# A change to a kernel

A Trainium2 kernel in raw Bass. Each change is traced through the code before it is run; then its result is given, and at the end why.

## The inputs

From the reference program:

~~~python
D_MODEL = 1024
BATCH = 1
SEQ = 256
DEPTH = 2
CHUNK = 64
BRANCH_W = 512
N_BRANCH = 3
EPS = 1e-6
SG_BLOCK = 128
SG_GROUPS = 4
SG_GROUP_W = BRANCH_W // SG_GROUPS
MLA_HEADS = 8
MLA_NOPE = 64
MLA_ROPE = 32
MLA_QK = MLA_NOPE + MLA_ROPE
MLA_V = 64
MLA_Q_RANK = 256
MLA_KV_RANK = 128
ROPE_THETA = 10000.0
Q_BLOCK = 128
GLA_HEADS = 4
GLA_DK = 64
GLA_DV = 128
GLA_GATE_RANK = 16
GLA_TAU = 16.0
SPLITS = (BRANCH_W, BRANCH_W, BRANCH_W,
          MLA_Q_RANK, MLA_KV_RANK, MLA_ROPE, MLA_HEADS * MLA_V,
          GLA_HEADS * GLA_DK, GLA_HEADS * GLA_DK, GLA_HEADS * GLA_DV,
          GLA_GATE_RANK, GLA_HEADS * GLA_DV,
          N_BRANCH * D_MODEL)
IN_COLS = sum(SPLITS)
DEPTH_2 = 1
HEAD_DIM = 64
GRID_W = 64
N_MEM = 256
NA_HEADS = 6
NA_WIN_ROWS = 8
NA_WIN_COLS = 16
ML_HEADS = 4
ML_CHUNK = 64
GDN_HEADS = 6
GDN_CHUNK = 64
CONV_K = 5
N_DIR = 2
XA_HEADS = 4
XA_HEAD_DIM = D_MODEL // XA_HEADS
D_FF = 4 * D_MODEL
NA_WIDTH = NA_HEADS * HEAD_DIM
def setup_inputs(seed=0):
    out = dict(first_inputs(seed))
    for name, value in second_inputs(seed + 1).items():
        if name != "x":
            out[name + "_2"] = value
    return out
def setup_inputs(seed=0):
    import zlib
    import numpy as np
    out = dict(_drawn_inputs(seed))
    spreads = {}
    factors = {'sg_ln_g': 8.0,
     'sg_ln_b': 8.0,
     'sg_b': 7.864,
     'mla_cq_g': 8.0,
     'mla_ckv_g': 8.0,
     'mla_q_g': 8.0,
     'mla_k_g': 8.0,
     'gla_o_g': 5.069,
     'norm_mix_w_2': 3.162,
     'na_rel_bias_2': 8.0,
     'ml_i_bias_2': 64.0,
     'ml_norm_w_2': 28.445,
     'gdn_norm_w_2': 8.0,
     'norm_xa_w_2': 8.0,
     'norm_mem_w_2': 8.0,
     'norm_ffn_w_2': 11.812,
     'norm_out_w_2': 8.13}
    for name, (base, spread) in spreads.items():
        noise = np.random.default_rng([zlib.crc32(name.encode()), seed]).standard_normal(out[name].shape)
        drawn = base * np.exp(spread * noise) if base else spread * noise
        out[name] = jnp.asarray(drawn.astype(out[name].dtype))
    for name, factor in factors.items():
        out[name] = (out[name] * factor).astype(out[name].dtype)
    return out
~~~

## The kernel

This version passes the check below. Parts that the changes do not touch are left out, as marked.

~~~python
from contextlib import ExitStack
import numpy as np
import concourse.bass as bass
from concourse import mybir
from concourse.alu_op_type import AluOpType as ALU
F32 = mybir.dt.float32
F32R = mybir.dt.float32r
I32 = mybir.dt.int32
I8 = mybir.dt.int8
ACT = mybir.ActivationFunctionType
X = mybir.AxisListType.X
P = 128
S = 256
T = S // P
# ... lines 15 to 18 left out
NEG = -1e30
RSQRT_GUESS = 0x5F3759DF
DEPTH = 2
# ... lines 22 to 33 left out
NGATE = 6
# ... lines 35 to 42 left out
NH, HD, GW = 6, 64, 64
MLH = 4
# ... lines 45 to 55 left out
CHUNKS = 4
CHUNK_W = KD // CHUNKS * 528
RAW, RING_HI = 6, 4
LAYER_CHUNKS = CHUNKS * (len(SLOTS1) + NGATE + 3 + 2)
# ... lines 60 to 66 left out
def build(nc, A, out):
    ctx = ExitStack()
    with ctx:
# ... lines 70 to 73 left out
        def ev(name):
            if name not in sems:
                sems[name] = ctx.enter_context(nc.semaphore(name))
            return sems[name]
        def done(eng, ins, name):
            if isinstance(name, tuple):
                sem, value = name
            else:
                made[name] = made.get(name, 0) + 1
                sem, value = ev(name), made[name]
            ins.then_inc(sem, 1)
            eng.wait_ge(sem, value)
        xT = sb("xT", [P, KD, S])
        xn = sb("xn", [P, T * D])
        hT = sb("hT", [P, 2, KD, S], F32R)
        ring = sb("ring", [P, RAW, CHUNK_W])
        ring_lo = nc.alloc_sbuf_tensor_at("ring_lo", [P, RAW, CHUNK_W], F32R, offset=nc.sbuf_base - 4 * RAW * CHUNK_W)
        ring_hi = sb("ring_hi", [P, RING_HI, CHUNK_W], F32R)
        proj_all = sb("proj", [P, T * COL_GATE])
        arena = sb("arena", [P, ARENA_W])
        arena_r = nc.alloc_sbuf_tensor_at("arena_r", [P, ARENA_W], F32R, offset=nc.sbuf_base - 4 * ARENA_W)
        tiny = sb("tiny", [P, 544])
        ident = sb("ident", [P, P])
        blk = sb("blk", [P, P])
        causal = sb("causal", [P, 2, P])
        ones = sb("ones", [P, P])
        sel = sb("sel", [MLH, MLH, CH])
        cols = sb("cols", [P, R_END])
        rin = sb("rin", [P, 32])
        rout = sb("rout", [P, 32])
        rtmp = sb("rtmp", [P, 32])
        ssq = sb("ssq", [P, 32])
        posi = sb("posi", [P, T], I32)
        posf = sb("posf", [P, T])
        freq = sb("freq", [P, HALF])
        trig = sb("trig", [P, 2, T, 2 * HALF])
        stat_all = sb("stat_all", [P, 24])
        smax = sb("smax", [P, 16])
        ssum = sb("ssum", [P, 16])
        stat = sb("stat", [P, T, 8])
        gdec = sb("gdec", [P, 4])
        level = sb("level", [P, 2, 6, CH], I8)
        own = sb("own", [P, 2, CH])
        own_eye = sb("own_eye", [P, CH])
        psum = ctx.enter_context(nc.psum_tensor("psum", [P, 8, BANK], F32))
        def at(where, off, *shape):
            n = int(np.prod(shape))
            ap = where[:, off:off + n]
            if len(shape) == 1:
                return ap
            names = "abcde"[:len(shape)]
            return ap.rearrange("p (%s) -> p %s" % (" ".join(names), " ".join(names)),
                                **dict(zip(names[1:], shape[1:])))
        proj = at(proj_all, 0, T, COL_GATE)
        gate = at(arena, 0, 3 * KD, S)
        RA, RB, RC, PB = 6144, 9216, 13312, 17408
        qk = at(arena, RA, T, 2 * MH, MQK)
        sc = at(arena, RA, 3, 1024)
        qkT = at(arena, RB, 2 * MH, S)
        pT = at(arena, RB, 3, MH, P)
        tmp = at(arena, RC, 3072)
        y0T = at(tmp, 1024, 4, S)
        mv = at(arena, RC + 3072, T, MH * NOPE)
        yT = at(arena_r, RB, 2, 2, 4, S)
        sgw = at(arena, PB, 4, P)
        sgwT = at(arena, PB + 512, 4, P)
        ln_g = at(arena, PB + 1024, 512)
        ln_b = at(arena, PB + 1536, 512)
        wuq = at(arena, PB + 2048, 2, MH * MQK)
        wukv = at(arena, PB + 3584, 1024)
        qk_g = at(arena, PB + 4608, 2, MQK)
        o_g = at(arena, PB + 4800, GDV)
        wgu = at(arena, PB + 4928, 256)
        rows = at(arena, PB + 5952, P)
# ... lines 148 to 154 stand in the diff
        gate_b = sb("gate_b", [P, 3 * KD * DEPTH])
        rx = sb("rx", [P, T])
        rx_more = sb("rx_more", [P, T])
        rx_row = sb("rx_row", [P, S])
        flag = sb("flag", [P, 1])
        ang, ang1, ang2 = at(arena, 0, T, HALF), at(arena, 0, T * HALF), at(arena, 64, T * HALF)
        cn = at(xn, 0, T, 384)
        cT = at(xn, 768, 3, S)
        glrT = at(xn, 0, S)
        gl_la = at(xn, 1024, T, 256)
        gl_b = at(xn, 1536, T, 256)
        gl_qk = at(arena, RA, T, 512)
        gl_ks = at(arena, RA + 1024, T, 256)
        gl_e = at(arena, RA + 1536, T, 256)
        gl_st = at(arena, RA + 2048, 3, 2, P)
        gl_e2 = at(xn, 512, T, 256)
        gl_qkT = at(arena, RB, 4, S)
        gl_att = at(arena, RB + 1024, T, 4, P)
        gl_o = at(arena, RC, T, 512)
        gl_sq = at(arena, RC + 1024, T, 512)
        proj2 = at(proj_all, 0, T, 2600)
        gd = at(proj_all, 5200, T, 1152)
        gd_th = at(arena, 6144, 9, S)
        nstrict = at(proj_all, 7504, 2, CH)
        first = at(proj_all, 7760, 2, 64)
        mirror = at(proj_all, 7888, P)
        gd_T = at(arena, 0, 6, S)
        gd_sq = at(arena, 1536, 24, HD)
        gd_kbT = at(arena, 1536, T, 2, 3, P)
        gd_x = at(arena, 1536, T, 2, 2, GNH // 2, CH)
        gd_u = at(arena, 1536, T, 2, GNH, HD)
        gd_kb = at(arena, 3072, T, 2, GNH, HD)
        gd_inv = at(arena, 4608, T, 2, GNH, CH)
        gd_invT = at(arena, 3072, T, 2, 2, GNH // 2, CH)
        gd_ao = at(xn, 0, T, D)[:, :, 0:GNH // 2 * 2 * CH].rearrange("p t (d h n) -> p t d h n", d=2, h=GNH // 2)
        gd_wk = at(arena, 3072, T, 2, 3, P)
        zt = at(arena, 4608, T, 384)
        gd_o = at(arena, 4608, T, 2, GNH, HD)
        gd_att = at(arena, 6144, T, 2, GNH, CH)
        gd_a = at(arena, 7680, T, 2, GNH, CH)
        gd_st = at(arena, 7680, 4, 2, 3, HD)
        gd_ks = at(arena, 9216, T, 2, GNH, HD)
        gd_kbe = proj2[:, :, 0:768].rearrange("p t (d h n) -> p t d h n", d=2, h=GNH)
        gd_vb = proj2[:, :, C_MLQ:C_MLQ + 768].rearrange("p t (d h n) -> p t d h n", d=2, h=GNH)
        gd_vn = at(arena, 15744, T, 2, GNH, HD)
        mem_sq = at(arena, 9216, D)
        na_T = at(arena, 10752, 6, S)
        na_s = [at(proj_all, 5200, 2, 3, S), at(arena, 10752, 2, 3, S)]
        na_raw = at(arena, 17280, T, NH, S)
        na_pT = at(arena, 17280, 24, P)
        ml_row = at(arena, 12288, 2, 2, S)
        ml_max = at(arena, 13312, 3, 2, S)
        ml_n = at(arena, 12288, T, 2, MLH, HD + 1)
        ml_c = at(arena, 13328, 2, 4, 2, HD + 1)
        ml_T = at(arena, 14848, 4, S)
        ml_k = at(arena, 15872, T, 2, MLH, HD)
        ml_p = at(arena, 20352, T, 2, MLH, CH)
        ml_v = at(arena, 21376, T, MLH, HD + 1)
        ot = at(arena, 21896, T, 256)
        conv = at(arena, 20352, 9, S)
        PC = 22656
        ml_w, gd_w = at(arena, PC, 256), at(arena, PC + 256, 384)
        if_b, dt_b, a_log = at(arena, PC + 640, 16), at(arena, PC + 656, 12), at(arena, PC + 668, 12)
        y2T = at(arena_r, 12288, 2, KD, S)
        xaT = at(arena_r, 0, 2, KD, S)
        y2 = at(xn, 0, T, D)
        ml_if = at(tiny, 64, T, 16)
        sp = at(tiny, 96, T, 20)
        spl = at(tiny, 136, T, 20)
        cum = at(tiny, 176, 80)
        ml_b, ml_bl = at(tiny, 176, T, 8), at(tiny, 192, T, 8)
        gd_c, gd_cl = at(tiny, 208, T, 12), at(tiny, 232, T, 12)
# ... lines 227 to 287 left out
        lo_at = {}
        def w_cols(w, c0, n, more=False):
            rows_ = KD // CHUNKS
            for c in range(CHUNKS):
                src = w[c * rows_ * P:(c + 1) * rows_ * P, c0:c0 + n].rearrange("(k p) n -> p k n", p=P)
                if more:
                    i = len(chunks) - CHUNKS + c
                    parts, k, width = chunks[i]
                    chunks[i] = (parts + [(width, n, src)], k, width + n)
                else:
                    chunks.append(([(0, n, src)], rows_, n))
# ... lines 299 to 308 left out
        for l in range(DEPTH):
# ... lines 310 to 339 left out
        def _(pe):
# ... lines 341 to 344 left out
            def take_chunk():
# ... lines 346 to 351 left out
                pe.wait_ge(ev("wlo_ready"), c + 1)
# ... lines 353 to 501 left out
            for l in range(DEPTH):
# ... lines 503 to 576 left out
                for t in range(T):
                    b = pv[t]
                    for pr in range(MH // 2):
                        for k in range(t + 1):
                            for z in range(2):
                                h = 2 * pr + z
                                src = pT[:, 0, h, :] if t == 0 else pT[:, 1 + h // 4, 2 * (h % 4) + k, :]
                                m = mm(b[64 * z:64 * z + 64, pr * P:(pr + 1) * P], mv[:, k, h * NOPE:(h + 1) * NOPE], src,
# ... lines 585 to 732 left out
            def memory_rows():
# ... lines 734 to 736 left out
                for q, src in enumerate((ml_g, ml_bl)):
                    for d in range(2):
                        for t in range(T):
                            c = ((q * 2 + d) * 2 + t) * P
                            m = turn_(b[0:MLH, c:c + P], src[:, t, d * 4:d * 4 + 4], ident[:, :])
# ... lines 742 to 764 left out
                    for d in range(2):
                        head_pairs(("kk", t, d), lambda o, p, r: gd_T[o:o + 64, 3 + p, t * P + r:t * P + r + CH],
                                   lambda o, p, r: gd_kbT[o:o + 64, t, d, p, r:r + CH])
                return stage
            def query_products():
                for t in range(T):
                    head_pairs(("kq", t), lambda o, p, r: gd_T[o:o + 64, 3 + p, t * P + r:t * P + r + CH],
                               lambda o, p, r: gd_T[o:o + 64, p, t * P + r:t * P + r + CH])
            p2(1, {1: conv_turns(0), 2: conv_turns(1)})
            p2(2, {0: cumulated, 1: conv_turns(2), 2: decay_rows(0)})
            p2(3, {0: decay_rows(1), 1: key_turns, 2: scaled_key_turns})
            p2(4, {0: key_products(0), 1: key_products(1), 2: query_products})
            memory_rows()
            p2_copied(1, 2)
            for t in range(T):
                turns(("mlT", t), [proj2[:, t, C_MLQ + k * P:C_MLQ + (k + 1) * P] for k in range(4)])
            def memory_turns(*gs):
                pe.wait_ge(ev("diag_ready"), 1)
                for g in gs:
                    b = open_bank(pe, ("memT", g))
                    for k in range(2):
                        for t in range(T):
                            c = t * D + (2 * g + k) * P
                            m = mm(b[:, k * S + t * P:k * S + (t + 1) * P], xn[:, c:c + P], mem_diag[:, t, :], start=True, stop=True)
                    filled(m, ("memT", g))
            memory_turns(0, 1)
            def memory_maxima():
                pe.wait_ge(ev("mlm_ready"), 1)
                b = open_bank(pe, "mlcol")
                for q in range(3):
                    for t in range(T):
                        for d in range(2):
                            c = (q * 2 + t) * 8 + d * 4
                            m = turn_(b[:, c:c + 4], ml_max[0:MLH, q, d, t * P:(t + 1) * P], ident[0:MLH, 0:MLH])
                filled(m, "mlcol")
                for t in range(T):
                    for d in range(2):
                        b = open_bank(pe, ("mrow", t, d))
                        for h in range(MLH):
                            for r in (0, CH):
                                m = mm(b[r:r + CH, h * CH:(h + 1) * CH], sel[0:MLH, h, :],
                                       ml_max[0:MLH, 0, d, t * P + r:t * P + r + CH], start=True, stop=True)
                        filled(m, ("mrow", t, d))
            def crossed(tag, lhs, rhs, col):
                banks, done_ = [open_bank(pe, (*tag, z)) for z in range(2)], {}
                for p in range(GNH // 2):
                    for d in range(2):
                        o = col(d) * (GNH // 2 * CH) + p * CH
                        for c in range(2):
                            for odd in range(2):
                                row, to, z = lhs(c, odd)
                                m = mm(banks[z][CH * to:CH * to + CH, o:o + CH], rhs[0](c, odd, d, p, slice(CH * row, CH * row + CH)),
                                       rhs[1](c, odd, d, p, slice(CH * row, CH * row + CH)), start=True, stop=True)
                                done_[z] = m
                for z in range(2):
                    filled(done_[z], (*tag, z))
            def inverse_level(k):
                for t in range(T):
                    copied(pe, *[("inv0", t, z) if k == 1 else ("ty", k - 1, t, z) for z in range(2)])
                    if k == 1:
                        copied(pe, ("ao", t))
                    crossed(("tx", k, t), lambda c, odd: (c ^ odd, c, c ^ odd),
                            (lambda c, odd, d, p, q: gd_ao[q, t, d, p, :] if odd else gd_a[q, t, d, 2 * p, :],
                             lambda c, odd, d, p, q: gd_invT[q, t, c, 1 - d, p, :]), lambda d: d)
                for t in range(T):
                    copied(pe, ("tx", k, t, 0), ("tx", k, t, 1))
                    if k > 1:
                        copied(pe, ("tz", k - 1, t, 0), ("tz", k - 1, t, 1))
                    if k < 5:
                        crossed(("ty", k, t), lambda c, odd: (c, c ^ odd, c),
                                (lambda c, odd, d, p, q: gd_inv[q, t, d, 2 * p + odd, :],
                                 lambda c, odd, d, p, q: gd_x[q, t, c ^ odd, d, p, :]), lambda d: 1 - d)
# ... lines 837 to 842 stand in the diff
                    mm(banks[z][:, 2 * S:3 * S], mirror[:, :], na_raw[:, t, 4 + z, :], start=True, stop=False, skip_group_check=True)
                for r in range(3):
                    for z in range(2):
                        o = 64 * z
                        m = mm(banks[z][:, r * S:(r + 1) * S], na_T[o:o + 64, r, t * P:(t + 1) * P], na_T[o:o + 64, 3 + r, :],
                               start=False, stop=True, skip_group_check=True)
                        if r == 2:
                            filled(m, ("nas", t, z))
            def window_turns(t):
                pe.wait_ge(ev("nap_ready"), 6 * (t + 1))
                for q in range(3):
                    flat = na_s[t][:, :, :, :].rearrange("p z r n -> p (z r n)")
                    turns(("napT", t, q), [flat[:, (4 * q + k) * P:(4 * q + k + 1) * P] for k in range(4)])
            pe.wait_ge(ev("inv0_ready"), 1)
            for t in range(T):
                crossed(("inv0", t), lambda c, odd: (c, c ^ odd, c),
                        (lambda c, odd, d, p, q: gd_inv[q, t, d, 2 * p + odd, :], lambda c, odd, d, p, q: own_eye[q, :]), lambda d: 1 - d)
            banks, moved = [open_bank(pe, ("ao", t)) for t in range(T)], {}
            for swap in range(2):
                for d in range(2):
                    for p in range(GNH // 2):
                        for t in range(T):
                            r = CH * (t ^ swap)
                            o = (d * (GNH // 2) + p) * CH
                            m = mm(banks[t][CH - r:2 * CH - r, o:o + CH], own_eye[r:r + CH, :], gd_a[r:r + CH, t, d, 2 * p + 1, :],
                                   start=True, stop=True)
                            moved[t] = m
            for t in range(T):
                filled(moved[t], ("ao", t))
            def window_heads():
                p2_copied(3, 4)
                for t in range(T):
                    for q in range(2):
                        turns(("naT", t, q), [proj2[:, t, (3 * q + k) * P:(3 * q + k + 1) * P] for k in range(3)])
            def memory_scores():
                copied(pe, ("mlT", 0), ("mlT", 1))
                for t in range(T):
                    b = open_bank(pe, ("mqk", t), 2)
                    for r in (0, CH):
                        for h in range(MLH):
                            o, c = 64 * (h % 2), BANK * (h % 2) + (h // 2) * CH
                            n = slice(t * P + r, t * P + r + CH)
                            m = mm(b[r:r + CH, c:c + CH], ml_T[o:o + 64, 2 + h // 2, n], ml_T[o:o + 64, h // 2, n],
                                   start=True, stop=True)
                    filled(m, ("mqk", t))
            def memory_states():
                pe.wait_ge(ev("mle_ready"), 1)
                b = open_bank(pe, "mldec")
                for n in range(4):
                    for z in range(2):
                        m = mm(b[64 * z:64 * z + 64, n * 4:n * 4 + 4], first[:, n % 2, :], ml_e[:, 3, n // 2, z::2], start=True, stop=True)
                filled(m, "mldec")
                pe.wait_ge(ev("mlk_ready"), 1)
                for d in range(2):
                    b = open_bank(pe, ("mu", d), 2)
                    for j in range(3):
                        n = j if d == 0 else 3 - j
                        r = CH * (n % 2)
                        for h in range(MLH):
                            o, c = 64 * (h % 2), BANK * (j % 2) + (j // 2) * 130 + (h // 2) * 65
                            m = mm(b[o:o + 64, c:c + 65], ml_k[r:r + CH, n // 2, d, h, :], ml_v[r:r + CH, n // 2, h, :],
                                   start=True, stop=True)
                    filled(m, ("mu", d))
            def memory_products(t):
                if t == 0:
                    copied(pe, ("mu", 0), ("mu", 1))
                    pe.wait_ge(ev("mlp_ready"), 1)
                for d in range(2):
                    b = open_bank(pe, ("mint", t, d), 2)
                    for h in range(MLH):
                        o, c = 64 * (h % 2), BANK * (h % 2) + (h // 2) * 65
                        for n in (2 * t, 2 * t + 1):
                            j = n if d == 0 else 3 - n
                            r = CH * (n % 2)
                            m = mm(b[r:r + CH, c:c + 65], ml_T[o:o + 64, h // 2, n * CH:(n + 1) * CH], ml_c[o:o + 64, d, j, h // 2, :],
                                   start=True, stop=True)
                    filled(m, ("mint", t, d))
                chunk_pairs(("mia", t), MLH, 65, lambda d, h, q: ml_p[q, t, d, h, :], lambda d, h, q: ml_v[q, t, h, :])
            def delta_decays():
                b = open_bank(pe, "gdec2")
                for n in range(4):
                    for z in range(2):
                        m = mm(b[64 * z:64 * z + 64, n * 6:n * 6 + 6], first[:, n % 2, :], gd_e[:, 2, n // 2, z::2], start=True, stop=True)
                filled(m, "gdec2")
            def delta_factors(t):
                copied(pe, ("tz", 5, t, 0), ("tz", 5, t, 1))
                pe.wait_ge(ev("gdv_ready"), 1)
                chunk_pairs(("gu2", t), GNH, CH, lambda d, h, q: gd_inv[q, t, d, h, :], lambda d, h, q: gd_vb[q, t, d, h, :])
                for d in range(2):
                    b = open_bank(pe, ("gw", t, d), 2)
                    for p in range(3):
                        for z in range(2):
                            for r in range(2):
                                q, c = slice(CH * r, CH * r + CH), BANK * r + p * CH
                                m = mm(b[64 * z:64 * z + 64, c:c + CH], gd_kbe[q, t, d, 2 * p + z, :],
                                       gd_inv[q, t, d, 2 * p + z, :], start=True, stop=True)
                    filled(m, ("gw", t, d))
            inverse_level(1)
            memory_turns(2, 3)
            memory_maxima()
            window_heads()
            copied(pe, *[("memT", g) for g in range(4)])
            keys = T_steps(("xk", 0), hT)
            next(keys)
            inverse_level(2)
            next(keys)
            inverse_level(3)
# ... lines 950 to 956 stand in the diff
            memory_products(0)
            memory_products(1)
            inverse_level(5)
            window_scores(1)
            run(keys)
            held.update(where[("xk", 0, g)][0] for g in range(2))
            delta_decays()
            delta_factors(0)
            delta_factors(1)
            let_go([("xk", 0, g) for g in range(2)])
            window_turns(0)
            window_turns(1)
            for t in range(T):
                copied(pe, *[("napT", t, q) for q in range(3)])
                b = open_bank(pe, ("napv", t))
                for h in range(NH):
                    for k in range(2):
                        i = ((t * 2 + h % 2) * 3 + h // 2) * 2 + k
                        m = mm(b[:, h * HD:(h + 1) * HD], na_pT[:, i, :], proj2[:, k, 768 + h * HD:768 + (h + 1) * HD],
                               start=(k == 0), stop=(k == 1))
                filled(m, ("napv", t))
            copied(pe, *[(n, t, d) for n in ("gu2", "gw") for t in range(T) for d in range(2)])
            def state_read(j, d):
                n = j if d == 0 else 3 - j
                t, r = n // 2, CH * (n % 2)
                copied(pe, ("kv", j - 1, d))
                b = open_bank(pe, ("ws", j, d), 2)
                for h in range(GNH):
                    o, c = 64 * (h % 2), BANK * (h % 2) + (h // 2) * HD
                    m = mm(b[r:r + CH, c:c + HD], gd_wk[o:o + 64, t, d, h // 2, r:r + CH], gd_st[o:o + 64, j, d, h // 2, :],
                           start=True, stop=True)
                filled(m, ("ws", j, d))
            def state_write(j, d):
                n = j if d == 0 else 3 - j
                t, r = n // 2, CH * (n % 2)
                if j:
                    copied(pe, ("ws", j, d))
                else:
                    pe.wait_ge(ev("vn0_ready"), d + 1)
                b = open_bank(pe, ("kv", j, d))
                for h in range(GNH):
                    o, c = 64 * (h % 2), (h // 2) * HD
                    m = mm(b[o:o + 64, c:c + HD], gd_ks[r:r + CH, t, d, h, :], gd_vn[r:r + CH, t, d, h, :],
                           start=True, stop=True)
                filled(m, ("kv", j, d))
            def mixed_turns(name, k0, k1):
                for t in range(T):
                    turns(("yT2", name, t), [y2[:, t, k * P:(k + 1) * P] for k in range(k0, k1)])
            keys, values = T_steps(("xk", 1), hT), cols_steps(("xv", 0), hT)
            state_write(0, 0)
            state_write(0, 1)
            next(keys)
            state_read(1, 0)
            state_read(1, 1)
            next(keys)
            state_write(1, 0)
            state_write(1, 1)
            next(keys)
            state_read(2, 0)
            state_read(2, 1)
            next(keys)
            state_write(2, 0)
            state_write(2, 1)
            copied(pe, ("napv", 0), ("napv", 1))
            mixed_turns("na", 0, 3)
            next(values)
            state_read(3, 0)
            state_read(3, 1)
            pe.wait_ge(ev("mlstm_mixed"), 1)
            mixed_turns("ml", 3, 5)
            next(values)
            copied(pe, ("ws", 3, 0), ("ws", 3, 1))
# ... lines 1029 to 1041 left out
            mixed = rows_T_steps(("wo2",), y2T, KD, lambda k: pe.wait_ge(ev("lo_made"), SPLITS1 * DEPTH + 2 * (1 + k // 3 if k < 5 else 3)))
# ... lines 1043 to 1072 left out
            pe.wait_ge(ev("lo_made"), SPLITS1 * DEPTH + 6 + XH)
# ... lines 1074 to 1085 left out
        def _(dve):
# ... lines 1087 to 1098 left out
            def weights_lo(n):
                for _ in range(n):
# ... lines 1101 to 1103 left out
                    V.tensor_tensor(chunk_view(ring_lo, RAW, c), chunk_view(ring, RAW, c), plain(chunk_view(ring_hi, RING_HI, c)),
                                    ALU.subtract).then_inc(ev("wlo_ready"), 1)
# ... lines 1106 to 1162 left out
            for l in range(DEPTH):
# ... lines 1164 to 1274 left out
                for j, (t, h0, hn) in enumerate(SC):
# ... lines 1276 to 1278 left out
                    v(V.memset(s3[0:CH, :, n - CH:n], NEG))
# ... lines 1280 to 1392 left out
                lo_at["second"] = lo_next[0]
# ... lines 1394 to 1397 left out
                def low_merged(q):
                    m = merged[:, 2 * q:2 * q + 2, :]
# ... lines 1400 to 1402 left out
                def branch_gated(i, q):
# ... lines 1404 to 1406 left out
                    m = merged[:, 2 * q:2 * q + 2, :].rearrange("p a b -> p (a b)")
# ... lines 1408 to 1410 left out
                def branch_added(i, q):
                    c = KD * BRANCHES[i] + 2 * q
                    gt = gate[:, c:c + 2, :].rearrange("p a b -> p (a b)")
                    m = merged[:, 2 * q:2 * q + 2, :].rearrange("p a b -> p (a b)")
# ... lines 1415 to 1438 left out
                lo_at["merged"] = lo_next[0]
            mix = DEPTH * LAYER_CHUNKS
# ... lines 1441 to 1449 left out
            def conv_taps(j):
                b, dst = gd_th[:, j, :], conv[:, j, :]
                dve.wait_ge(ev("tap_ready"), j + 1)
                for k in (0, 1, 3, 4):
                    o = k - 2
                    lo, hi = max(0, -o), S - max(0, o)
                    v(V.scalar_tensor_tensor(out=dst[:, lo:hi], in0=b[:, lo + o:hi + o], scalar=tap(k, j), in1=dst[:, lo:hi],
# ... lines 1457 to 1462 left out
            def gate_inputs():
                copied(dve, *[("p2", 0, t, q) for t in range(T) for q in range(2)])
                dve.wait_ge(ev("second_in"), 16 * N_SECOND_DMA)
# ... lines 1466 to 1504 left out
            def running_maxima():
                copied(dve, "mlrow")
                v(V.memset(ml_m[0:MLH, :, :], 0.0))
                for j in range(4):
                    for d in range(2):
                        n = j if d == 0 else 3 - j
                        src, dst = ml_row[0:MLH, 0, d, n * CH:(n + 1) * CH], ml_max[0:MLH, 0, d, n * CH:(n + 1) * CH]
                        if d:
                            src, dst = src[:, ::-1], dst[:, ::-1]
                        v(V.tensor_tensor_scan(dst, src, src, ml_m[0:MLH, d, j:j + 1], ALU.max, ALU.max))
                        e = n * CH + (0 if d else CH - 1)
                        v(V.tensor_tensor(ml_m[0:MLH, d, j + 1:j + 2], ml_max[0:MLH, 0, d, e:e + 1], ml_row[0:MLH, 1, d, e:e + 1], ALU.add))
                for q in range(2):
                    for d in range(2):
                        src = ml_m[0:MLH, d, q:q + 4]
                        if d:
                            src = src[:, ::-1]
                        dst = ml_max[0:MLH, 1 + q, d, :].rearrange("p (a b) -> p a b", a=4)
                        v(V.tensor_copy(dst, bc(src, 2, CH)), "mlm_ready" if (q, d) == (1, 1) else "dve")
# ... lines 1524 to 1539 left out
            def key_products(t):
                for d in range(2):
                    a3 = by_parity(gd_a[:, t, d, :, :])
                    v(V.tensor_tensor(a3, a3, two_banks(("kk", t, d)), ALU.mult), free(("kk", t, d)))
            def query_products(t):
                for d in range(2):
                    a3 = by_parity(gd_att[:, t, d, :, :])
                    v(V.tensor_tensor(a3, a3, two_banks(("kq", t)), ALU.mult), free(("kq", t)) if d else "dve")
# ... lines 1548 to 1616 left out
            def head_norm(src, heads, c0, gate_, name):
                dst = y2[:, :, c0:c0 + heads * HD]
                d4 = dst.rearrange("p t (h n) -> p t h n", h=heads)
                for t in range(T):
                    v(V.tensor_tensor(d4[:, t, :, :], src[:, t, 0, :, 0:HD], src[:, t, 1, :, 0:HD], ALU.add))
                sq = src[:, :, 0, :, 0:HD]
# ... lines 1623 to 1716 left out
            residual_sum(2, ("wo", DEPTH - 1), 0)
            residual_sum(2, ("wo", DEPTH - 1), 1)
            residual_low(2, 0, R_MIX)
            residual_sum(2, ("wo", DEPTH - 1), 2)
            residual_low(2, 1, R_MIX)
            residual_sum(2, ("wo", DEPTH - 1), 3)
# ... lines 1723 to 1934 left out
        def _(act):
# ... lines 1936 to 1969 left out
            for l in range(DEPTH):
# ... lines 1971 to 2112 left out
                for q in range(4):
                    act.wait_ge(ev("merged_ready"), 4 * l + q + 1)
                    a(AC(hT[:, 0, 2 * q:2 * q + 2, :], merged[:, 2 * q:2 * q + 2, :], ACT.Copy, scale=0.5), "mhi_ready")
# ... lines 2116 to 2130 left out
            mix = DEPTH * LAYER_CHUNKS
# ... lines 2132 to 2134 left out
            residual_hi(("wo", DEPTH - 1), R_MIX, 0)
            residual_hi(("wo", DEPTH - 1), R_MIX, 1)
            residual_hi(("wo", DEPTH - 1), R_MIX, 2)
            hi_until(3)
            residual_hi(("wo", DEPTH - 1), R_MIX, 3)
# ... lines 2140 to 2158 left out
            act.wait_ge(ev("second_in"), 16 * N_SECOND_DMA)
# ... lines 2160 to 2357 left out
                    b = full(act, n).rearrange("p (a b) -> p a b", a=2)
                    a(AC(h1[:, k % 4, :, :], b, ACT.Relu), free(n))
                    a(AC(h1[:, k % 4, :, :], h1[:, k % 4, :, :], ACT.Square))
                    a(AC(h1T[:, 0, 2 * k:2 * k + 2, :], h1[:, k % 4, :, :], ACT.Copy), "h1hi_ready")
            for _ in range(7):
                weights_hi()
            for t in range(T):
                for h in range(2):
                    c = t * D + h * BANK
                    copied(act, ("f2", t, h))
                    a(AC(at(proj_all, 2048, BANK), xn[:, c:c + BANK], ACT.Square, accum_out=ssq[:, 2 * t + h:2 * t + h + 1]), "final_ssq")
                act.wait_ge(ev("final_rms"), t + 1)
                h = 1 - t
                a(AC(final[:, t, h, :], final[:, t, h, :], ACT.Copy, scale=rx[:, t:t + 1]), "half_ready")
                act.dma_start(out[0, t * P:(t + 1) * P, h * BANK:(h + 1) * BANK], final[:, t, h, :]).then_inc(ev("stored"), 16)
        @block.gpsimd
        def _(pool):
            G = nc.gpsimd
            def g(ins, name="pool"):
                done(pool, ins, name)
            pool.dma_start(posi[:, :], A["positions"].rearrange("a (t p) -> p (a t)", p=P),
                           allow_slow_non_contiguous=True).then_inc(ev("pos_in"), 16)
            g(G.memset(ones[:, :], 1.0))
            g(G.memset(ident[:, :], 0.0))
            g(G.affine_select(out=ident[:, :], in_=ident[:, :], compare_op=ALU.not_equal, fill=1.0, base=0,
                              pattern=[[-1, P]], channel_multiplier=1), "ident_ready")
            for i in range(HALF):
                f = np.float32(1.0) / np.power(np.float32(THETA), np.float32(i) * np.float32(2.0) / np.float32(ROPE))
                g(G.memset(freq[:, i:i + 1], float(np.float32(f))), "const_ready" if i == HALF - 1 else "pool")
            def masks():
                g(G.memset(blk[:, :], 0.0))
                for r in (0, CH):
                    g(G.memset(blk[r:r + CH, r:r + CH], 1.0))
                g(G.affine_select(out=causal[:, 0, :], in_=blk[:, :], compare_op=ALU.is_ge, fill=0.0, base=0,
                                  pattern=[[1, P]], channel_multiplier=-1))
                g(G.affine_select(out=causal[:, 1, :], in_=blk[:, :], compare_op=ALU.is_ge, fill=0.0, base=0,
                                  pattern=[[-1, P]], channel_multiplier=1))
                g(G.memset(sel[:, :, :], 0.0))
                g(G.affine_select(out=sel[:, :, :], in_=sel[:, :, :], compare_op=ALU.not_equal, fill=1.0, base=0,
                                  pattern=[[-1, MLH], [0, CH]], channel_multiplier=1))
                g(G.memset(level[:, :, :, :], 0), "const_ready")
            def levels():
                for k in range(6):
                    w = 2 ** k
                    for side in range(2):
                        low = side * w
                        for r in (0, CH):
                            m = level[r:r + CH, side, k, :].rearrange("p (b w) -> p b w", w=2 * w)
                            m = m[:, :, w:2 * w] if side == 0 else m[:, :, 0:w]
                            g(G.memset(m, 1))
                            g(G.affine_select(out=m, in_=m, compare_op=ALU.is_ge, fill=0.0, base=-low,
                                              pattern=[[-2 * w, CH // (2 * w)], [0, w]], channel_multiplier=1))
                            g(G.affine_select(out=m, in_=m, compare_op=ALU.is_ge, fill=0.0, base=low + w - 1,
                                              pattern=[[2 * w, CH // (2 * w)], [0, w]], channel_multiplier=-1),
                              "level_ready" if (k, side, r) == (5, 1, CH) else "pool")
            def layer_vectors(l):
                if l:
                    pool.wait_ge(ev("y2_ready"), l)
                for dst, src in ((sgw, A["sg_w"][l].rearrange("g i j -> i g j")),
                                 (ln_g, across(A["sg_ln_g"][l], 512)),
                                 (ln_b, across(A["sg_ln_b"][l], 512)),
                                 (wuq, A["mla_w_uq"][l].rearrange("(k p) n -> p k n", p=P)),
                                 (wukv, A["mla_w_ukv"][l]),
                                 (qk_g[:, 0, :], across(A["mla_q_g"][l], MQK)),
                                 (qk_g[:, 1, :], across(A["mla_k_g"][l], MQK)),
                                 (o_g, across(A["gla_o_g"][l], GDV)),
                                 (wgu[0:GRANK, :], A["gla_w_gate"][l]),
                                 (wgu[GRANK:GRANK + 1, :], A["gla_b_gate"][l:l + 1, :])):
                    pool.dma_start(dst, src).then_inc(ev("layer_in"), 16)
            def second_vectors():
                pool.wait_ge(ev("y2_ready"), DEPTH)
                for dst, src in ((ml_w, across(A["ml_norm_w_2"][0], 256)), (gd_w, across(A["gdn_norm_w_2"][0], 384)),
# ... lines 2430 to 2460 stand in the diff
            levels()
# ... lines 2462 to 2471 stand in the diff
                m64 = mirror[:, 64 * r:64 * r + 64]
                g(G.affine_select(out=m64, in_=m64, compare_op=ALU.not_equal, fill=1.0, base=-63 - 64 * r,
                                  pattern=[[1, 64]], channel_multiplier=1))
            for r in (0, CH):
                q = slice(r, r + CH)
                g(G.tensor_copy(own_eye[q, :], ident[q, q]))
                for d in range(2):
                    g(G.tensor_copy(own[q, d, :], causal[q, d, q]))
                    g(G.tensor_tensor(nstrict[q, d, :], ident[q, q], causal[q, d, q], ALU.subtract))
# ... lines 2481 to 2486 stand in the diff
        def _(sp_):
            for t in range(T):
                sp_.dma_start(xn[:, t * D:(t + 1) * D], A["x"][0, t * P:(t + 1) * P, :]).then_inc(ev("x_in"), 16)
            for c, (parts, _, _) in enumerate(chunks):
                if c == RAW:
                    for r0, row_src in ((R_MIX, A["norm_mix_w_2"].rearrange("l (k p) -> (l k) p", p=P)),
                                    (R_XA, A["norm_xa_w_2"].rearrange("l (k p) -> (l k) p", p=P)),
                                    (R_MEM, A["norm_mem_w_2"].rearrange("l (k p) -> (l k) p", p=P)),
                                    (R_FFN, A["norm_ffn_w_2"].rearrange("l (k p) -> (l k) p", p=P)),
                                    (R_CQ, A["mla_cq_g"].rearrange("l (k p) -> (l k) p", p=P)),
                                    (R_CKV, A["mla_ckv_g"]),
                                    (R_SGB, A["sg_b"].rearrange("l g p -> (l g) p")),
                                    (R_CONV, A["gdn_conv_w_2"][0].rearrange("k (j p) -> (k j) p", p=P))):
                        sp_.dma_start(rows[r0:r0 + row_src.shape[0], :], row_src).then_inc(ev("rows_in"), 16)
                    for l in range(DEPTH):
                        sp_.dma_start(gate_rows[3 * KD * l:3 * KD * (l + 1), :],
                                      A["b_gate"][l].rearrange("(a n) -> a n", n=P)).then_inc(ev("rows_in"), 16)
                if c >= RAW:
                    sp_.wait_ge(*release[c - RAW])
                for w0, w, src in parts:
                    sp_.dma_start(chunk_view(ring, RAW, c)[:, :, w0:w0 + w], src).then_inc(ev(f"raw_full{c % RAW}"), 16)
            for t in range(T):
                sp_.wait_ge(ev("out_ready"), t + 1)
                sp_.dma_start(out[0, t * P:(t + 1) * P, t * BANK:(t + 1) * BANK], final[:, t, t, :]).then_inc(ev("stored"), 16)
            sp_.wait_ge(ev("stored"), 16 * 2 * T)
_INS = ['x', 'positions', 'norm_g', 'w_in', 'b_gate', 'sg_ln_g', 'sg_ln_b', 'sg_w', 'sg_b', 'mla_cq_g', 'mla_ckv_g',
        'mla_w_uq', 'mla_w_ukv', 'mla_q_g', 'mla_k_g', 'gla_w_gate', 'gla_b_gate', 'gla_o_g', 'w_branch', 'w_out',
        'mem_2', 'norm_mix_w_2', 'w_in_2', 'na_rel_bias_2', 'ml_i_bias_2', 'ml_f_bias_2', 'ml_norm_w_2',
        'gdn_conv_w_2', 'gdn_a_log_2', 'gdn_dt_bias_2', 'gdn_norm_w_2', 'w_out_2', 'norm_xa_w_2', 'norm_mem_w_2',
        'w_xq_2', 'w_xkv_2', 'w_xo_2', 'norm_ffn_w_2', 'w_ff1_2', 'w_ff2_2', 'norm_out_w_2']
def kernel(**inputs):
    import numpy as _np
    import concourse.bacc as _bacc
    from concourse import mybir as _mybir
    from concourse.bass_utils import run_bass_kernel_spmd as _run
    nc = _bacc.Bacc("TRN2", target_bir_lowering=False, num_devices=1)
    arrays, args = {}, {}
    for name in _INS:
        a = _np.ascontiguousarray(inputs[name])
        arrays[f"in_{name}"] = a
        args[name] = nc.dram_tensor(f"in_{name}", a.shape, _mybir.dt.from_np(a.dtype), kind="ExternalInput").ap()
    out = nc.dram_tensor("out_0", (1, S, D), F32, kind="ExternalOutput").ap()
    build(nc, args, out)
    r = _run(nc, [arrays], core_ids=[0])
    return r.results[0]["out_0"]
~~~

## The check

Each version is built for the chip and then run in the instruction-level simulator with its race detector on. The run must end, and the outputs must be finite and agree with the reference within bounds. A version can fail by a data race, a semaphore race, a deadlock, NaN or inf, wrong values, a read of memory that it has not written, or a refusal by the build. The simulator fills memory that was never written with NaN and refuses most reads of bytes that still belong to an earlier tile. The race detector takes semaphore waits and drains, with what follows from them, as order. Queue order serves between TensorE's matmuls and transposes, except in the row-tile case below; on another engine it does not order a compute instruction's write after an earlier compute instruction's read, whatever the distance. It also counts as data races, when nothing orders them, two engines on one PSUM bank and 32-partition quadrant, reads included; two matmuls from different row tiles of one tiling mode into one bank and quadrant; and two Pool instructions in which different Q7 cores both read or both write the same 16 partitions, the cores being counted from each operand's start partition. A wait on an engine's compute instruction covers its earlier compute instructions. Most reads of SBUF or PSUM bytes last written under another tensor's name are refused, padding included.

## Change 1, to the kernel above

~~~diff
--- before.py
+++ after.py
@@ -148,7 +148,8 @@
         gate_rows = at(arena, 512, P)
         N_LAYER_DMA = 10
         N_ROWS_DMA = 10
-        N_SECOND_DMA = 30
+        N_SECOND_DMA = 6
+        N_BIAS_DMA = 12
         merged = at(arena, RA, KD, S)
         x_sq = at(arena, RC, KD, S)
         sq_sum = at(arena, RC + 2048, S)
@@ -837,6 +838,7 @@
                     chunk_pairs(("tz", k, t), GNH, CH, lambda d, h, q: gd_x[q, t, q.start // CH ^ h % 2, d, h // 2, :],
                                 lambda d, h, q: gd_inv[q, t, d, h, :])
             def window_scores(t):
+                pe.wait_ge(ev("bias_ready"), t + 1)
                 banks = [open_bank(pe, ("nas", t, z), 2) for z in range(2)]
                 for z in range(2):
                     mm(banks[z][:, 0:2 * S], mirror[:, :], na_raw[:, t, z:z + 3:2, :], start=True, stop=False, skip_group_check=True)
@@ -950,7 +952,6 @@
             memory_scores()
             memory_states()
             inverse_level(4)
-            pe.wait_ge(ev("bias_ready"), 1)
             copied(pe, *[("naT", t, q) for t in range(T) for q in range(2)])
             window_scores(0)
             next(keys)
@@ -2430,31 +2431,27 @@
                                  (if_b[:, 0:8], across(A["ml_i_bias_2"][0], 8)), (if_b[:, 8:16], across(A["ml_f_bias_2"][0], 8)),
                                  (dt_b, across(A["gdn_dt_bias_2"][0], 12)), (a_log, across(A["gdn_a_log_2"][0], 12))):
                     pool.dma_start(dst, src).then_inc(ev("second_in"), 16)
-            bias_step = [0]
             def relative_bias(t):
                 bias = A["na_rel_bias_2"]
                 rows_n, cols_n = bias.shape[2], bias.shape[3]
+                pool.wait_ge(ev("wlo_ready"), DEPTH * LAYER_CHUNKS + (30, 33)[t])
                 for rl in range(2):
                     for h in range(NH):
-                        if h % 2 == 0:
-                            bias_step[0] += 1
-                            pool.wait_ge(ev("wlo_ready"), lo_at["second"] + bias_step[0])
                         off = h * rows_n * cols_n + (7 - 2 * t - rl) * cols_n + 15 - 63
                         src = bass.AP(tensor=bias.tensor, offset=bias.offset + off, ap=[[1, 64], [cols_n, 4], [1, GW]])
                         dst = na_raw[64 * rl:64 * rl + 64, t, h, :].rearrange("p (a b) -> p a b", a=4)
-                        pool.dma_start(dst, src).then_inc(ev("second_in"), 16)
+                        pool.dma_start(dst, src).then_inc(ev("bias_in"), 16)
             def memory():
                 pool.wait_ge(ev("y2_ready"), DEPTH)
                 pool.dma_start(mem, A["mem_2"][0].rearrange("(t p) d -> p t d", p=P)).then_inc(ev("mem_in"), 16)
-            def window_mask():
-                pool.wait_ge(ev("second_in"), 16 * N_SECOND_DMA)
-                pool.wait_ge(ev("wlo_ready"), lo_at["merged"] - 2)
+            def window_mask(t):
+                pool.wait_ge(ev("bias_in"), 16 * N_BIAS_DMA * (t + 1))
                 for r in range(2):
-                    a3 = na_raw[64 * r:64 * r + 64, :, :, :].rearrange("p t h (a b) -> p (t h a) b", b=GW)
+                    a3 = na_raw[64 * r:64 * r + 64, t, :, :].rearrange("p h (a b) -> p (h a) b", b=GW)
                     lo, hi = a3[:, :, 0:48], a3[:, :, 16:64]
-                    g(G.affine_select(out=lo, in_=lo, compare_op=ALU.is_ge, fill=NEG, base=8 - 63, pattern=[[0, 48], [1, 48]],
+                    g(G.affine_select(out=lo, in_=lo, compare_op=ALU.is_ge, fill=NEG, base=8 - 63, pattern=[[0, 24], [1, 48]],
                                       channel_multiplier=1))
-                    g(G.affine_select(out=hi, in_=hi, compare_op=ALU.is_ge, fill=NEG, base=7 - 16 + 63, pattern=[[0, 48], [-1, 48]],
+                    g(G.affine_select(out=hi, in_=hi, compare_op=ALU.is_ge, fill=NEG, base=7 - 16 + 63, pattern=[[0, 24], [-1, 48]],
                                       channel_multiplier=-1), "bias_ready" if r else "pool")
             masks()
             layer_vectors(0)
@@ -2462,10 +2459,7 @@
             for l in range(1, DEPTH):
                 layer_vectors(l)
             second_vectors()
-            for t in range(T):
-                relative_bias(t)
             memory()
-            window_mask()
             copied(pool, *[("wo", DEPTH - 1, g) for g in range(4)])
             g(G.memset(mirror, 0.0))
             for r in range(2):
@@ -2481,6 +2475,10 @@
             g(G.memset(first[:, :, :], 0.0))
             for r in range(2):
                 g(G.memset(first[64 * r:64 * r + 1, r, :], 1.0), "second_const" if r else "pool")
+            relative_bias(0)
+            relative_bias(1)
+            window_mask(0)
+            window_mask(1)
             pool.wait_ge(ev("mixed_ready"), 1)
             pool.dma_start(out_g, across(A["norm_out_w_2"], D)).then_inc(ev("tail_in"), 16)
         @block.sync
~~~

### Trace

1. The hunks in order.
 - Constants: `N_SECOND_DMA` goes from 30 to 6; `N_BIAS_DMA = 12` is new.
 - TensorE: `window_scores(t)` gains a wait on `bias_ready` for `t + 1`; the single wait for 1 before `window_scores(0)` goes.
 - Pool, `relative_bias(t)`: `bias_step` and its paced waits go; one wait on `wlo_ready` at `DEPTH * LAYER_CHUNKS + (30, 33)[t]` comes; the DMAs count on a new semaphore, `bias_in`.
 - Pool, `window_mask(t)`: split by `t`, waits `bias_in` at `16 * N_BIAS_DMA * (t + 1)`; the `wlo_ready` wait at `lo_at["merged"] - 2` goes; the pattern count goes from 48 to 24.
 - Pool order: the bias loads and masks move behind `copied(pool, wo)` and the `second_const` work, as loads 0, 1 and then masks 0, 1.

2. Is 6 the right count for `second_in`? `second_vectors` issues `ml_w`, `gd_w`, `if_b[:, 0:8]`, `if_b[:, 8:16]`, `dt_b` and `a_log`: six DMAs, 96 increments. The old 30 was 6 plus 2 × 2 × 6 = 24 bias loads. The waits in the DVE's `gate_inputs` and in the ACT program use the constant, so both ask for 96. The total is complete and nothing else printed adds to `second_in`, so these waits mean all six have landed.

3. Is 12 right per `t`? `rl` takes 2 values and `h` takes 6, so 12 DMAs and 192 increments for each `t`; 384 for both. The two mask waits are 192 and 384. The sums agree.

4. Shapes in `window_mask(t)`. `na_raw[64r:64r+64, t, :, :]` is [64, 6, 256]; with `b=GW=64` and `a=4`, `(h a)` is 24. `lo` and `hi` are [64, 24, 48], against patterns `[0, 24], [±1, 48]`. They match. The operation is SBUF to SBUF on Pool, so no PSUM rule is touched. Each `g` waits for its own instruction, so `hi`, which overlaps `lo` in columns 16 to 47, follows it in order.

5. The count of `bias_ready`. In each call only the second `g` with `r = 1` carries the name, so mask 0 makes it 1 and mask 1 makes it 2. Mask 0's last step is also after its three others by the `g` waits. `window_scores(0)` waits for 1 and reads `na_raw[:, 0]`; `window_scores(1)` waits for 2 and reads `na_raw[:, 1]`. `mirror` is written by Pool before either bias load, in the same chain of waits. That side closes.

6. Can the late position deadlock? Pool must pass `copied(pool, wo)`, then `wlo_ready` at mix + 30 and mix + 33. `wlo_ready` is raised by the DVE as chunks are split, six raw slots deep. TensorE takes chunks in the `p2` passes and in `next(keys)` before `window_scores(0)`, and each `take_chunk` needs `c + 1`. The slot lists that fix how many chunks precede it are left out, and so are the DVE's calls of `weights_lo`. The printed lines show no cycle: a value of mix + 30 needs only chunk mix + 23 released with six slots. No deadlock can be read off.

7. Who owned the bytes of `na_raw` before? It spans words 17280 to 20352 of the arena, over `sgw`, `sgwT`, `ln_g`, `ln_b` and part of `wuq` from `PB = 17408`. Those belong to the mixing layers; `second_vectors` has waited `y2_ready` for `DEPTH`, and Pool has since waited for the last `wo` copies. The new load comes later than the old one, so the dropped `lo_at["merged"] - 2` pacing is outlived. `na_pT` shares the same words, but it comes behind `window_scores`.

8. Now the wait inside `window_mask(0)`: `pool.wait_ge(ev("bias_in"), 16 * N_BIAS_DMA * (t + 1))`, value 192. What is in flight there? The order is `relative_bias(0)`, `relative_bias(1)`, `window_mask(0)`, `window_mask(1)`. Pool issues 12 DMAs for `t = 0`, waits on `wlo_ready`, issues 12 more for `t = 1`, and only then waits for 192. Between the two groups there is no wait on `bias_in`; `wlo_ready` counts DVE subtractions and says nothing of these DMAs. So up to 24 DMAs can be adding to one semaphore, 384 increments in all, when the wait asks for 192.

9. Does the shared Pool queue make the first 192 belong to `t = 0`? The Trainium skill's page on DMA says that each DMA runs over as many as 16 SDMA engines that finish independently, that nothing orders DMAs across them, and that two DMAs in flight on one semaphore can let a wait pass before the earlier one has fully landed. For example, eleven loads of `t = 0` give 176; if the twelfth has 15 of 16 increments, the count is 191, and one increment from the first load of `t = 1` makes 192. The mask then runs while one engine's share of the `t = 0` rows is still landing.

10. Consequence of step 9. The wait for 192 can be met by different sets of increments, which is a semaphore race by the check's terms. The same gap leaves the mask's read and write of `na_raw[:, 0]` unordered with the last DMA write, a data race that follows from it. The second wait, 384, is the full total and is sound. In the old form all bias loads were covered by one wait for the total of 480, so this partial wait is new.

11. The remaining place: `out_g` load after `mixed_ready` stays last on Pool, behind the masks, which TensorE needs before mixing anyway. It closes.

12. Weighing. Counts, shapes, `bias_ready` and buffer lifetimes close on printed lines; the chunk pacing cannot be fully checked but shows no fault. The partial wait on `bias_in` with both groups issued is present on every schedule, since program order alone puts the `t = 1` issues ahead of it. The forecast is a semaphore race at `window_mask(0)`, with the data race on `na_raw` as its shadow.

Verdict before the run: it fails with a semaphore race (chance of passing: 10 in 100).

### Result

The version failed with a semaphore race.

~~~text
SemaphoreRace: Pool (I-14221) waits for semaphore $222 bias_in >= 192, which can be met by Pool (I-14193) (incremented it to 16), Pool (I-14194) (incremented it to 32), Pool (I-14195) (incremented it to 48), Pool (I-14196) (incremented it to 64), Pool (I-14197) (incremented it to 80), Pool (I-14198) (incremented it to 96), Pool (I-14199) (incremented it to 112), Pool (I-14200) (incremented it to 128), Pool (I-14201) (incremented it to 144), Pool (I-14202) (incremented it to 160), Pool (I-14203) (incremented it to 176), Pool (I-14204) (incremented it to 192) and also by Pool (I-14206) (incremented it to 208), Pool (I-14207) (incremented it to 224), Pool (I-14208) (incremented it to 240), Pool (I-14209) (incremented it to 256), Pool (I-14210) (incremented it to 272), Pool (I-14211) (incremented it to 288), Pool (I-14212) (incremented it to 304), Pool (I-14213) (incremented it to 320), Pool
~~~

## Trying a fix

Steps 8 and 9 found it: the refused wait is `bias_in >= 192` in `window_mask(0)`; I-14193 to I-14204 are the 12 loads of `relative_bias(0)`, and I-14206 onward, from 208, those of `relative_bias(1)`. The message is cut after 320. A semaphore per `t` keeps the early issue.

~~~diff
--- before.py
+++ after.py
@@ -2441,10 +2441,10 @@
                         src = bass.AP(tensor=bias.tensor, offset=bias.offset + off, ap=[[1, 64], [cols_n, 4], [1, GW]])
                         dst = na_raw[64 * rl:64 * rl + 64, t, h, :].rearrange("p (a b) -> p a b", a=4)
-                        pool.dma_start(dst, src).then_inc(ev("bias_in"), 16)
+                        pool.dma_start(dst, src).then_inc(ev(f"bias_in{t}"), 16)
             def memory():
                 pool.wait_ge(ev("y2_ready"), DEPTH)
                 pool.dma_start(mem, A["mem_2"][0].rearrange("(t p) d -> p t d", p=P)).then_inc(ev("mem_in"), 16)
             def window_mask(t):
-                pool.wait_ge(ev("bias_in"), 16 * N_BIAS_DMA * (t + 1))
+                pool.wait_ge(ev(f"bias_in{t}"), 16 * N_BIAS_DMA)
                 for r in range(2):
                     a3 = na_raw[64 * r:64 * r + 64, t, :, :].rearrange("p h (a b) -> p (h a) b", b=GW)
~~~

Each of `bias_in0` and `bias_in1` receives exactly 12 × 16 = 192 increments, so each mask waits for the full total of its own loads. The patch adds one semaphore, and the reported number 222 suggests room below 256. The remaining risk is a second fault hidden so far, such as a stall at the `wlo_ready` waits for 30 and 33, which rest on left-out lines. A pass is likely. Chance of passing: 88 in 100.

The patched version passed the check.

The run confirms that the two per-`t` waits are accepted and that no other fault stopped the run, the feared stall at the `wlo_ready` waits included; the patched version was not run on a chip. The patch cures the fault: each mask now waits for the full total of its own loads. Both groups can still be in flight together, so nothing of the change is given up; the price is one more semaphore.

## Why change 1 failed

The deciding rule is in the Trainium skill's DMA page: engines finish independently, so with two DMAs in flight on one semaphore a partial count does not say whose data landed.

The first kernel was protected by one wait for the full total, 16 × 30 = 480, on `second_in`.

A chip could be harmed too: the same page reports stale reads on trn2 from this arrangement.

The trace in hindsight. Steps 8 to 10 decided it, and the message bears them out.

One statement in step 6 is false: "needs only chunk mix + 23 released with six slots". `wlo_ready` at mix + 30 covers chunk mix + 29. Its raw slot was last used by mix + 23, but `ring_hi` has `RING_HI` = 4 slots, so its high part also reuses the slot of mix + 25.

That step rested partly on left-out lines, the slot lists and the calls of `weights_lo`. The patched version keeps the `wlo_ready` waits, so its deadlock doubt is settled for the simulator.

Step 7's list of earlier owners is incomplete: `mv` ends at arena word 17408, so `na_raw` also covers its last 128 words, from 17280. `mv` belongs to the mixing layers too, and the passing run shows no fault there.

The data race named in step 10 was not reported; the patched version passed without it, since each wait covers its whole group.

To carry over. Where a wait asks for only part of what DMAs add to a semaphore, as when one wait for the total is split, check the DMAs that the wait does not count. Each must be issued after that wait, or after the counted DMAs are known to have completed; otherwise the count does not show which transfer landed.
